# A change to a kernel

A Trainium2 kernel in raw Bass. Each change is traced through the code before it is run; then its result is given, and at the end why.

## The inputs

From the reference program:

~~~python
D_MODEL = 1024
BATCH = 1
SEQ = 512
DEPTH = 1
DEC_BATCH = 1
DEC_SEQ = 1024
PAST_LEN = 128
HEAD_DIM = 64
HQ_A = 8
HKV_A = 2
H_B = 8
D_MIX = (HQ_A + H_B) * HEAD_DIM
SPLITS = (HQ_A * HEAD_DIM,
          HQ_A * HEAD_DIM + HKV_A * HEAD_DIM,
          HQ_A * HEAD_DIM + 2 * HKV_A * HEAD_DIM,
          HQ_A * HEAD_DIM + 2 * HKV_A * HEAD_DIM + H_B * HEAD_DIM,
          HQ_A * HEAD_DIM + 2 * HKV_A * HEAD_DIM + 2 * H_B * HEAD_DIM)
D_IN = HQ_A * HEAD_DIM + 2 * HKV_A * HEAD_DIM + 3 * H_B * HEAD_DIM
WINDOW = 128
BLK = 128
ROPE_THETA = 500000.0
ROT_DIM = HEAD_DIM // 4
GRID_W = 64
NA_ROWS = 8
NA_COLS = 16
NA_QROWS = 2
N_COLBLK = GRID_W // NA_COLS
KEY_COLS = 2 * NA_COLS
N_EXPERTS = 16
CAP_FACTOR = 2
D_EXPERT = 2 * D_MODEL
RMS_EPS = 1e-6
NEG_INF = -1e30
kernel_name = "hymba_window_natten_ec_moe_encoder"
_drawn_inputs = setup_inputs
def setup_inputs(seed: int = 0) -> dict:
    key = jax.random.key(seed)
    ks = jax.random.split(key, 16)
    f32 = jnp.float32
    nrm = lambda k, shape, s: jax.random.normal(k, shape, f32) * s
    return {
        "x_prompt": nrm(ks[0], (BATCH, SEQ, D_MODEL), 1.0),
        "x_sample": nrm(ks[1], (DEC_BATCH, DEC_SEQ, D_MODEL), 1.0),
        "g_attn": 1.0 + nrm(ks[2], (DEPTH, D_MODEL), 0.01),
        "w_in": nrm(ks[3], (DEPTH, D_MODEL, D_IN), D_MODEL ** -0.5),
        "g_out_a": 1.0 + nrm(ks[4], (DEPTH, HQ_A * HEAD_DIM), 0.01),
        "g_out_b": 1.0 + nrm(ks[5], (DEPTH, H_B * HEAD_DIM), 0.01),
        "sink_a": nrm(ks[6], (DEPTH, HQ_A), 0.5),
        "rpb_b": nrm(ks[7], (DEPTH, H_B, 2 * NA_ROWS - 1, 2 * NA_COLS - 1), 0.1),
        "w_out": nrm(ks[8], (DEPTH, D_MIX, D_MODEL), D_MIX ** -0.5),
        "g_ffn": 1.0 + nrm(ks[9], (DEPTH, D_MODEL), 0.01),
        "w_router": nrm(ks[10], (DEPTH, D_MODEL, N_EXPERTS), D_MODEL ** -0.5),
        "w_gate": nrm(ks[11], (DEPTH, N_EXPERTS, D_MODEL, D_EXPERT), D_MODEL ** -0.5),
        "w_up": nrm(ks[12], (DEPTH, N_EXPERTS, D_MODEL, D_EXPERT), D_MODEL ** -0.5),
        "w_down": nrm(ks[13], (DEPTH, N_EXPERTS, D_EXPERT, D_MODEL), D_EXPERT ** -0.5),
        "g_final": 1.0 + nrm(ks[14], (D_MODEL,), 0.01),
    }
def setup_inputs(seed=0):
    import zlib
    import numpy as np
    out = dict(_drawn_inputs(seed))
    spreads = {}
    factors = {'g_attn': 3.62,
     'g_out_a': 7.271,
     'g_out_b': 17.638,
     'sink_a': 64.0,
     'g_ffn': 6.211,
     'g_final': 32.886}
    for name, (base, spread) in spreads.items():
        noise = np.random.default_rng([zlib.crc32(name.encode()), seed]).standard_normal(out[name].shape)
        drawn = base * np.exp(spread * noise) if base else spread * noise
        out[name] = __import__('jax').numpy.asarray(drawn.astype(out[name].dtype))
    for name, factor in factors.items():
        out[name] = (out[name] * factor).astype(out[name].dtype)
    return out
~~~

## The kernel

This version passes the check below. Parts that the changes do not touch are left out, as marked.

~~~python
import numpy as np
from contextlib import ExitStack
import concourse.bass as bass
from concourse import mybir
F32 = mybir.dt.float32
F32R = mybir.dt.float32r
BF16 = mybir.dt.bfloat16
U32 = mybir.dt.uint32
ACT = mybir.ActivationFunctionType
ALU = mybir.AluOpType
AX = mybir.AxisListType
P = 128
D = 1024
DT = D // P
S_TOK, P_TOK = 1024, 512
TOK = S_TOK + P_TOK
TILES = TOK // P
S_TILES = S_TOK // P
GROUP = 512
G_TILES = GROUP // P
GROUPS = TOK // GROUP
HD = 64
ROT_HALF = 8
GRID_W = 64
KEY_ROWS = 8
QA, KA, QB, KB = 4, 1, 4, 4
V_CHUNKS = 5
# ... lines 28 to 34 stand in the diff
EXPERTS = 16
DF = 2048
FT = DF // P
# ... lines 38 to 46 stand in the diff
def buffers(nc, ctx):
    def sb(name, shape, dt=F32):
        return ctx.enter_context(nc.sbuf_tensor(name, shape, dt))
    def ps(name, shape, dt=F32):
        return ctx.enter_context(nc.psum_tensor(name, shape, dt))
    def sem(name):
        return ctx.enter_context(nc.semaphore(name))
    return sb, ps, sem
def three_pass(nc, out, stationary, moving, first, last):
    (sh, sl), (mh, ml) = stationary, moving
    nc.tensor.matmul(out, sh, mh, start=first, stop=False)
    nc.tensor.matmul(out, sh, ml, start=False, stop=False)
    return nc.tensor.matmul(out, sl, mh, start=False, stop=last)
START = 1
REFINE = 6
def inverse_root(dve, step, done, ss, rt, tmp, out, scale):
    mean, sq, corr = tmp
    dve.reciprocal(out, rt).then_inc(step, 1)
    dve.tensor_scalar(mean, ss, scale, EPS, ALU.mult, ALU.add).then_inc(step, 1)
    dve.wait_ge(step, done + 2)
    dve.tensor_tensor(sq, out, out, ALU.mult).then_inc(step, 1)
    dve.wait_ge(step, done + 3)
    dve.tensor_tensor(corr, sq, mean, ALU.mult).then_inc(step, 1)
    dve.wait_ge(step, done + 4)
    dve.tensor_scalar(sq, corr, -0.5, 1.5, ALU.mult, ALU.add).then_inc(step, 1)
# ... lines 72 to 77 stand in the diff
        sb, ps, sem = buffers(nc, ctx)
        X_SLOTS, W_SLOTS, AHEAD = 2, 3, 2
        x = sb("pj_x", [P, X_SLOTS, D])
        xn = sb("pj_xn", [P, D])
# ... lines 82 to 95 stand in the diff
        cos = sb("pj_cos", [P, GROUP])
# ... lines 97 to 103 stand in the diff
        w_in = [sem(f"pj_w_in{i}") for i in range(W_SLOTS)]
        table_in = sem("pj_table_in")
        squared = sem("pj_squared")
        root = sem("pj_root")
        refined = sem("pj_refined")
        normed = sem("pj_normed")
        transposed = sem("pj_transposed")
        hi_x = sem("pj_hi_x")
        lo_x = sem("pj_lo_x")
        hi_w = sem("pj_hi_w")
# ... lines 114 to 298 stand in the diff
KEY_COL = [0, 8, 24, 32]
BIAS_STRIPS = [0, 1, 3]
NEAR_KEYS = 12 * K_COLS
V_ROWS = P // K_COLS
NEAR_ROWS = [(0, 0, 12), (8, 4, 12), (0, 0, 8)]
GRID_H = [16, 16, 8]
V_TILES = [(0, V_ROWS * i) for i in range(4)] + [(S_TOK, V_ROWS * i) for i in range(2)]
class Window:
    def __init__(self, tile, first_key, keys, mask_at):
        self.window = True
        self.tile, self.first_key, self.keys, self.mask_at = tile, first_key, keys, mask_at
class Near:
    def __init__(self, number, kind, strip):
        self.window = False
        self.number, self.kind, self.strip = number, kind, strip
        self.group = 0 if kind < 2 else S_TOK
# ... lines 315 to 323 stand in the diff
        for b in range(tiles):
            lo, hi = max(b - 1, 0), min(b + 1, tiles - 1)
            window.append(Window(first + b, first + lo, (hi - lo + 1) * P, (lo - b + 1) * P))
    near = [Near(3 * strip + kind, kind, strip) for strip in range(STRIPS) for kind in range(3)]
    lead = 2
    turns = [b for pair in zip(window[lead:], near) for b in pair]
    return window[:lead] + turns + near[len(window) - lead:]
def attend(nc, d, keep):
    ctx = ExitStack()
    with ctx:
        sb, ps, sem = buffers(nc, ctx)
        blocks = attention_blocks()
        units = [(b, pair, bi) for bi, b in enumerate(blocks) for pair in range(PAIRS)]
        N = len(units)
        window_units = [sum(x[0].window for x in units[:u]) for u in range(N)]
        near_start = {b.number: PAIRS * bi for bi, b in enumerate(blocks) if not b.window}
        PROBS, STATS, FLIPS, OUTS, BIASES, V_SLOTS = 6, 4, 6, 2, 3, 2 * len(V_TILES)
# ... lines 341 to 344 left out
        bias = sb("at_bias", [P, BIASES, 2 * PAIRS, NEAR_KEYS])
# ... lines 346 to 349 left out
        ident = sb("at_ident", [P, P])
# ... lines 351 to 359 left out
        out_ps = [ps(f"at_out{i}", [P, 512]) for i in range(OUTS)]
        v_ps = [ps(f"at_v{i}", [P, 512]) for i in range(2)]
        const_in = sem("at_const_in")
# ... lines 363 to 376 left out
        v_turned = sem("at_v_turned")
        v_copied = sem("at_v_copied")
# ... lines 379 to 383 left out
        def _(sp):
            def load_bias(n):
                b = blocks[near_start[n] // PAIRS]
                slot, strip = n % BIASES, BIAS_STRIPS.index(1 if b.strip == 2 else b.strip)
                sp.dma_start(bias[:, slot, :, 0:b.keys],
                             d["near_bias"][b.kind, strip][:, :, 0:b.keys]).then_inc(bias_in[slot], 16)
                sp.dma_start(mask[:, slot, 0:b.keys],
                             d["near_mask"][b.kind, b.strip][:, 0:b.keys]).then_inc(bias_in[slot], 16)
            sp.dma_start(ident[:], d["ident"]).then_inc(const_in, 16)
            sp.dma_start(band[:], d["band"]).then_inc(const_in, 16)
            sp.dma_start(sink[:], d["sink"]).then_inc(const_in, 16)
            for n in range(BIASES):
                load_bias(n)
            for bi, b in enumerate(blocks):
# ... lines 398 to 400 left out
                else:
                    rows = d["o_grid"][(b.group // GRID_W) + b.q_row:(b.group // GRID_W) + b.q_row + Q_ROWS,
                                       b.strip * Q_COLS:(b.strip + 1) * Q_COLS, 512:1024]
                    sp.dma_start(rows, o[:, bi % 2, :]).then_inc(stored[bi % 2], 16)
# ... lines 405 to 409 left out
        def _(pool):
            def mask_bias(n):
                slot, keys = n % BIASES, blocks[near_start[n] // PAIRS].keys
                pool.wait_ge(bias_in[slot], 32 * (n // BIASES + 1))
                pool.tensor_tensor(bias[:, slot, :, 0:keys], bias[:, slot, :, 0:keys],
                                   mask[:, slot, 0:keys].unsqueeze(1).broadcast_to([P, 2 * PAIRS, keys]),
                                   ALU.add).then_inc(masked, 1)
            def stage_v(n):
                strip, i = divmod(n, len(V_TILES))
                t0 = V_TILES[i][0] + V_TILES[i][1] * GRID_W
# ... lines 420 to 426 stand in the diff
            for u in range(N):
                for n in step_of:
                    if u == (step_of[n - 2] + 1 if n >= 2 else 0):
                        stage_v(n)
                for n in near_start:
                    if u == (near_start[n - BIASES] + PAIRS + 2 if n >= BIASES else len(V_TILES)):
# ... lines 433 to 438 left out
        def _(act):
            for u in range(N + 1):
                if u < N:
                    b, r = units[u][0], u % STATS
                    act.wait_ge(bounded, u + 1)
                    for h in range(2):
                        p = probs[:, (2 * u + h) % PROBS, 0:b.keys]
                        act.activation(p, p, ACT.Exp, bias=neg_top[:, r, h:h + 1],
                                       accum_out=sums[:, r, h:h + 1]).then_inc(exped, 1)
# ... lines 448 to 464 left out
        def _(dve):
# ... lines 466 to 468 left out
            for u in range(N + 2):
# ... lines 470 to 497 left out
                if 1 <= u < N + 1:
# ... lines 499 to 512 left out
                    dve.tensor_copy(flipped[:, (2 * v + 1) % FLIPS, 0:keys],
                                    flip_ps[1][:, 0:keys]).then_inc(copied[1], 1)
                if u >= 2:
# ... lines 516 to 521 left out
                    if b.window:
                        dst = o[:, bi % 2, :].rearrange("p (h c e) -> p h c e", h=2, c=PAIRS)[:, :, pair, :]
                    else:
                        dst = o[:, bi % 2, pair * P:(pair + 1) * P].rearrange("p (h e) -> p h e", h=2)
                    own = out_ps[v % OUTS][:, 0:2 * (P + HD)].rearrange("p (h x) -> p h x", h=2)[:, :, 0:HD]
                    dve.tensor_tensor(dst, own,
                                      rden[:, r, :].unsqueeze(2).broadcast_to([P, 2, HD]),
                                      ALU.mult).then_inc(scaled, 1)
        @block.tensor
        def _(pe):
            pe.wait_ge(const_in, 48)
            for u in range(N + 2):
                if u < N:
                    b, pair, bi = units[u]
                    for h in range(2):
                        if u >= 1:
# ... lines 538 to 550 stand in the diff
                    for h in range(2):
                        pe.wait_ge(exped, 2 * v + h + 1)
                        if v >= 1:
                            pe.wait_ge(copied[h], v)
                        for c in range(0, units[v][0].keys, P):
                            last = nc.tensor.transpose(flip_ps[h][:, c:c + P],
                                                       probs[:, (2 * v + h) % PROBS, c:c + P], ident[:])
                        last.then_inc(flipped_ps, 1)
                if u >= 2:
                    v = u - 2
                    b, pair, bi = units[v]
                    if not b.window and pair == 0:
                        pe.wait_ge(v_copied, len(V_TILES) * (b.strip + 1))
                    if v >= OUTS:
                        pe.wait_ge(scaled, v - OUTS + 1)
                    for h in range(2):
                        pe.wait_ge(copied[h], v + 1)
# ... lines 568 to 574 stand in the diff
                            last = nc.tensor.matmul(out_ps[v % OUTS][:, h * P:(h + 1) * P],
                                                    flipped[:, (2 * v + h) % FLIPS, i * P:(i + 1) * P],
                                                    values, start=i == 0, stop=i == tiles - 1)
                    last.then_inc(weighed, 1)
                if u in v_step:
                    n = v_step[u]
                    if n >= 2:
                        pe.wait_ge(v_copied, n - 1)
                    pe.wait_ge(v_staged, PAIRS * (n + 1))
                    for c in range(PAIRS):
                        last = nc.tensor.transpose(v_ps[n % 2][:, c * P:(c + 1) * P], v_stage[:, n % 2, c, :],
                                                   ident[:])
                    last.then_inc(v_turned, 1)
EARLY_ROUNDS = {TILES - 2: 2, TILES - 1: 3, TILES: 2}
def take_best(dve, route, steps, done, prompt, r):
    found, placed, dropped = steps
    first, width = (PROMPT_AT, P_TOK) if prompt else (0, S_TOK)
    part, c = slice(first, first + EXPERTS), slice(8 * r, 8 * r + 8)
    rows, other = (route.rows[part, i, 0:width] for i in (r % 2, 1 - r % 2))
    if done:
        dve.wait_ge(dropped, done)
    dve.max(route.best[part, c], rows).then_inc(found, 1)
    dve.wait_ge(found, done + 1)
    dve.max_index(route.at[part, c], route.best[part, c], rows).then_inc(placed, 1)
    dve.match_replace(other, route.best[part, c], rows, -2.0).then_inc(dropped, 1)
def mix(nc, d, route):
    ctx = ExitStack()
    with ctx:
        sb, ps, sem = buffers(nc, ctx)
        HALF = D // 2
        w = sb("mx_w", [P, DT, D])
        w_hi = sb("mx_w_hi", [P, DT, D], F32R)
        w_lo = sb("mx_w_lo", [P, DT, D], F32R)
# ... lines 608 to 610 left out
        ident = sb("mx_ident", [P, P])
        eps = sb("mx_eps", [P, 1])
# ... lines 613 to 620 left out
        junk = sb("mx_junk", [P, D], BF16)
        ss1, rt1, rs1 = (sb(f"mx_{n}1", [P, 2]) for n in ("ss", "rt", "rs"))
        ss2, rt2, rs2 = (sb(f"mx_{n}2", [P, 1]) for n in ("ss", "rt", "rs"))
# ... lines 624 to 626 left out
        bank = [ps(f"mx_ps{i}", [P, 512]) for i in range(8)]
        const_in = sem("mx_const_in")
        late_in = sem("mx_late_in")
        w_in = [sem(f"mx_w_in{i}") for i in range(DT)]
        ready = sem("mx_ready")
        o_in = [sem(f"mx_o_in{i}") for i in range(2)]
        x_in = [sem(f"mx_x_in{i}") for i in range(2)]
        hi_w, lo_w = sem("mx_hi_w"), sem("mx_lo_w")
        squared = sem("mx_squared")
        root1, root2 = sem("mx_root1"), sem("mx_root2")
        refined = sem("mx_refined")
# ... lines 638 to 878 left out
    def __init__(self, sem, at_f, bank):
        self.steps = [sem(f"ch_{n}") for n in ("found", "placed", "dropped")]
        self.floated, self.turned, self.done = sem("ch_floated"), sem("ch_turned"), sem("ch_done")
        self.at_f, self.bank = at_f, bank
    READY = 6
def choose(dve, route, ch):
    early = sum(EARLY_ROUNDS.values())
# ... lines 886 to 892 left out
    at, best = ch.bank
# ... lines 894 to 902 left out
    at, best = ch.bank
# ... lines 904 to 907 left out
WIDE = 512
# ... lines 909 to 911 left out
W_COLS = ROWS4 * WIDE
UP_CHUNKS = 4 * QUARTERS
W_CHUNKS = UP_CHUNKS + HALVES * FT // ROWS4
def experts(nc, d, route):
    ctx = ExitStack()
    with ctx:
        sb, ps, sem = buffers(nc, ctx)
        SLOTS, AHEAD = 4, 3
        w = sb("ex_w", [P, SLOTS, W_COLS])
        w_hi = sb("ex_w_hi", [P, SLOTS, W_COLS], F32R)
        w_lo = sb("ex_w_lo", [P, SLOTS, W_COLS], F32R)
        ident = sb("ex_ident", [P, P])
# ... lines 924 to 952 left out
        turn_ps = [ps(f"ex_turn_ps{i}", [P, WIDE]) for i in range(2)]
        y_ps = [down_ps, up_ps]
        ch = Choice(sem, sb("ch_at_f", [ROWS, S_CAP]), [down_ps[0], down_ps[1]])
        const_in = sem("ex_const_in")
        w_in = [sem(f"ex_w_in{i}") for i in range(SLOTS)]
        hi_w = sem("ex_hi_w")
        lo_w = sem("ex_lo_w")
        chunk_done = sem("ex_chunk_done")
# ... lines 961 to 965 left out
        x_turned, hi_x, lo_x = sem("ex_x_turned"), sem("ex_hi_x"), sem("ex_lo_x")
# ... lines 967 to 1040 left out
            def split(n0, c):
                act.wait_ge(w_in[c % SLOTS], n0 * (16 // SLOTS) + 16 * (c // SLOTS + 1))
                act.activation(w_hi[:, c % SLOTS, :], w[:, c % SLOTS, :], ACT.Copy).then_inc(hi_w, 1)
# ... lines 1044 to 1092 left out
            def split(n0, c):
                dve.wait_ge(hi_w, n0 + c + 1)
                dve.tensor_tensor(w_lo[:, c % SLOTS, :], w[:, c % SLOTS, :], w_hi[:, c % SLOTS, :].bitcast(F32),
                                  ALU.subtract).then_inc(lo_w, 1)
# ... lines 1097 to 1223 left out
def finish(nc, d):
    ctx = ExitStack()
    with ctx:
        sb, ps, sem = buffers(nc, ctx)
        gain = sb("fi_gain", [P, D])
        eps = sb("fi_eps", [P, 1])
        x = sb("fi_x", [P, TILES, D])
        junk = sb("fi_junk", [P, D], BF16)
        ss, rt, rs = (sb(f"fi_{n}", [P, TILES]) for n in ("ss", "rt", "rs"))
        tmp = sb("fi_tmp", [P, 3])
        const_in, eps_set = sem("fi_const_in"), sem("fi_eps_set")
        x_in = [sem(f"fi_x_in{t}") for t in range(TILES)]
        stored = sem("fi_stored")
        squared, root, refined, normed = sem("fi_squared"), sem("fi_root"), sem("fi_refined"), sem("fi_normed")
# ... lines 1238 to 1249 left out
        def _(pool):
            pool.memset(eps[:], EPS).then_inc(eps_set, 1)
        @block.scalar
        def _(act):
            act.wait_ge(eps_set, 1)
            for t in range(TILES):
                act.wait_ge(x_in[t], 16)
                act.wait_ge(squared, t)
                act.activation(junk[:], x[:, t, :], ACT.Square, accum_out=ss[:, t:t + 1]).then_inc(squared, 1)
                act.wait_ge(squared, t + 1)
                act.activation(rt[:, t:t + 1], ss[:, t:t + 1], ACT.Sqrt, bias=eps[:],
                               scale=1.0 / D).then_inc(root, 1)
        @block.vector
        def _(dve):
            dve.wait_ge(const_in, 16)
            for t in range(TILES):
                dve.wait_ge(root, t + 1)
                inverse_root(dve, refined, t * REFINE, ss[:, t:t + 1], rt[:, t:t + 1],
                             [tmp[:, i:i + 1] for i in range(3)], rs[:, t:t + 1], 1.0 / D)
                dve.scalar_tensor_tensor(out=x[:, t, :], in0=x[:, t, :], scalar=rs[:, t:t + 1],
                                         in1=gain[:], op0=ALU.mult, op1=ALU.mult).then_inc(normed, 1)
def program(nc, d):
    d["o"] = nc.dram_tensor("o_scratch", [TILES, P, D], F32, kind="Internal").ap()
    d["o_grid"] = d["o"].rearrange("t (r c) e -> (t r) c e", c=GRID_W)
    d["h"] = nc.dram_tensor("h_scratch", [TOK, D], F32, kind="Internal").ap()
    d["acc"] = nc.dram_tensor("acc_scratch", [TOK, D], F32, kind="Internal").ap()
    d["x_tiles"] = d["x"].rearrange("g t p e -> (g t) p e")
    d["h_tiles"] = d["h"].rearrange("(t p) e -> t p e", p=P)
    d["acc_tiles"] = d["acc"].rearrange("(t p) e -> t p e", p=P)
# ... lines 1279 to 1290 stand in the diff
        sb, _, _ = buffers(nc, outer)
        route = Route(
            rows=sb("rows", [PROMPT_AT + EXPERTS, 2, S_TOK]),
            best=sb("best", [PROMPT_AT + EXPERTS, S_CAP]),
            at=sb("best_at", [PROMPT_AT + EXPERTS, S_CAP], U32),
            gates=sb("gates", [P, 2, EXPERTS]),
            index=sb("index", [P, 2, EXPERTS + 1], U32),
# ... lines 1298 to 1301 left out
def columns():
# ... lines 1303 to 1308 left out
    out += [span(va0)] + [span(vb0 + P * c) for c in range(V_CHUNKS - 1)]
    return np.array(out)
def near_positions(kind, strip):
    q0, k0, _ = NEAR_ROWS[kind]
    q, k = np.arange(P)[:, None], np.arange(NEAR_KEYS)[None, :]
    return q0 + q // Q_COLS, Q_COLS * strip + q % Q_COLS, k0 + k // K_COLS, KEY_COL[strip] + k % K_COLS
def constants():
    c = {}
    inv = np.float32(500000.0) ** (-(np.arange(ROT_HALF, dtype=np.float32) * np.float32(2.0))
                                   / np.float32(2 * ROT_HALF))
# ... lines 1319 to 1337 stand in the diff
    for kind in range(len(NEAR_ROWS)):
        rows = GRID_H[kind]
        for strip in range(STRIPS):
            qr, qc, kr, kc = near_positions(kind, strip)
            rs, cs = np.clip(qr - 4, 0, rows - KEY_ROWS), np.clip(qc - 8, 0, GRID_W - 16)
            ok = (kr >= rs) & (kr < rs + KEY_ROWS) & (kc >= cs) & (kc < cs + 16)
            masks.append(np.where(ok, 0.0, NEG).astype(np.float32))
    c["near_mask"] = np.stack(masks).reshape(len(NEAR_ROWS), STRIPS, P, NEAR_KEYS)
    c["ident"] = np.eye(P, dtype=np.float32)
    return c
def layouts(i):
# ... lines 1349 to 1353 left out
    bias = []
    for kind in range(len(NEAR_ROWS)):
        for strip in BIAS_STRIPS:
# ... lines 1357 to 1391 left out
~~~

## The check

Each version is built for the chip and then run in the instruction-level simulator with its race detector on. The run must end, and the outputs must be finite and agree with the reference within bounds. A version can fail by a data race, a semaphore race, a deadlock, NaN or inf, wrong values, a read of memory that it has not written, or a refusal by the build. The simulator fills memory that was never written with NaN and refuses most reads of bytes that still belong to an earlier tile.

## Change 1, to the kernel above

~~~diff
--- before.py
+++ after.py
@@ -28,7 +28,7 @@
 ROTATED = QA + KA
 CHUNKS = QA + KA + QB + KB + V_CHUNKS
 FIRST_V = CHUNKS - V_CHUNKS
-AGAIN = [*range(ROTATED), FIRST_V]
+TURN = [p + ROT_HALF if p < ROT_HALF else p - ROT_HALF if p < 2 * ROT_HALF else p for p in range(32)]
 EPS = 1e-6
 SCALE = float(HD) ** -0.5
 NEG = -1e30
@@ -38,9 +38,24 @@
 S_CAP, P_CAP = 2 * S_TOK // EXPERTS, 2 * P_TOK // EXPERTS
 CAP = S_CAP + P_CAP
 PROMPT_AT = 32
+class Tokens:
+    def __init__(self, sample, prompt):
+        self.sample, self.prompt = sample, prompt
+    def at(self, rows, chunk, first, n):
+        if first < S_TOK:
+            return self.sample[rows, chunk, first:first + n]
+        return self.prompt[rows, chunk, first - S_TOK:first - S_TOK + n]
+class Values:
+    def __init__(self, sample, prompt):
+        self.sample, self.prompt = sample, prompt
+    def tiles(self, first, n):
+        if first < S_TILES:
+            return self.sample[:, first:first + n, :]
+        return self.prompt[:, first - S_TILES:first - S_TILES + n, :]
 class Heads:
-    def __init__(self, q, k, v, vt):
+    def __init__(self, q, k, v, vt, x1_hi, x1_lo):
         self.q, self.k, self.v, self.vt = q, k, v, vt
+        self.x1_hi, self.x1_lo = x1_hi, x1_lo
 class Route:
     def __init__(self, rows, best, at, gates, index):
         self.rows, self.best, self.at, self.gates, self.index = rows, best, at, gates, index
@@ -72,6 +87,7 @@
     dve.wait_ge(step, done + 5)
     dve.tensor_tensor(out, out, sq, ALU.mult).then_inc(step, 1)
     dve.wait_ge(step, done + 6)
+FIRST_PREP = [1 + 4 * t for t in range(G_TILES)]
 def project(nc, d, keep):
     ctx = ExitStack()
     with ctx:
@@ -82,14 +98,14 @@
         junk = sb("pj_junk", [P, D], BF16)
         gain = sb("pj_gain", [P, D])
         eps = sb("pj_eps", [P, 1])
-        ss = sb("pj_ss", [P, G_TILES])
-        rt = sb("pj_rt", [P, G_TILES])
-        rs = sb("pj_rs", [P, G_TILES])
+        ss = sb("pj_ss", [P, TILES])
+        rt = sb("pj_rt", [P, TILES])
+        rs = sb("pj_rs", [P, TILES])
         tmp = sb("pj_tmp", [P, 3])
         ident = sb("pj_ident", [P, P])
-        rot = sb("pj_rot", [P, P])
-        x_hi = sb("pj_x_hi", [P, DT, GROUP], F32R)
-        x_lo = sb("pj_x_lo", [P, DT, GROUP], F32R)
+        x0_hi = sb("pj_x0_hi", [P, DT, GROUP], F32R)
+        x0_lo = sb("pj_x0_lo", [P, DT, GROUP], F32R)
+        x_hi, x_lo = [x0_hi, keep.x1_hi, x0_hi], [x0_lo, keep.x1_lo, x0_lo]
         w = sb("pj_w", [P, W_SLOTS, D])
         w_hi = sb("pj_w_hi", [P, W_SLOTS, DT, P], F32R)
         w_lo = sb("pj_w_lo", [P, W_SLOTS, DT, P], F32R)
@@ -97,7 +113,9 @@
         sin = sb("pj_sin", [P, GROUP])
         raw = sb("pj_raw", [P, 2, GROUP])
         turned = sb("pj_turned", [P, GROUP])
-        bank = [ps(f"pj_ps{i}", [P, 512]) for i in range(8)]
+        turn_ps = [ps(f"pj_turn{i}", [P, 512]) for i in range(4)]
+        out_ps = [ps(f"pj_out{i}", [P, 512]) for i in range(2)]
+        v_ps = ps("pj_v", [P, 512])
         const_in = sem("pj_const_in")
         eps_set = sem("pj_eps_set")
         x_in = [sem(f"pj_x_in{i}") for i in range(X_SLOTS)]
@@ -114,185 +132,218 @@
         lo_w = sem("pj_lo_w")
         chunk_done = sem("pj_chunk_done")
         taken = sem("pj_taken")
-        swapped = sem("pj_swapped")
+        shuffled = sem("pj_shuffled")
         rotated = sem("pj_rotated")
         again_done = sem("pj_again_done")
+        v_turned = sem("pj_v_turned")
+        v_copied = sem("pj_v_copied")
         block = ctx.enter_context(nc.Block())
+        N = GROUPS * CHUNKS
+        def next_tile(i, after):
+            g, n = divmod(i, CHUNKS)
+            if g + 1 < GROUPS and n - after in FIRST_PREP:
+                return (g + 1) * G_TILES + FIRST_PREP.index(n - after)
+            return None
         @block.sync
         def _(sp):
-            for dst, src in ((gain, d["g_attn"]), (ident, d["ident"]), (rot, d["rot"])):
-                sp.dma_start(dst[:], src).then_inc(const_in, 16)
-            with sp.Fori(0, GROUPS) as g:
-                for t in range(X_SLOTS):
-                    sp.wait_ge(normed, g * G_TILES + t + 1)
-                    sp.dma_start(x[:, t % X_SLOTS, :], d["x"][g, t]).then_inc(x_in[t % X_SLOTS], 16)
-                for n in range(W_SLOTS):
-                    sp.wait_ge(lo_w, g * CHUNKS + n + 1)
-                    sp.dma_start(w[:, n % W_SLOTS, :], d["w_in"][n]).then_inc(w_in[n % W_SLOTS], 16)
-                for t in range(X_SLOTS, G_TILES):
-                    sp.wait_ge(normed, g * G_TILES + t + 1)
-                    sp.dma_start(x[:, t % X_SLOTS, :], d["x"][g, t]).then_inc(x_in[t % X_SLOTS], 16)
-                sp.wait_ge(again_done, g * len(AGAIN) + 2)
+            def load_x(t):
+                if t >= X_SLOTS:
+                    sp.wait_ge(normed, t - X_SLOTS + 1)
+                sp.dma_start(x[:, t % X_SLOTS, :], d["x"][t // G_TILES, t % G_TILES]).then_inc(x_in[t % X_SLOTS], 16)
+            def load_w(i):
+                if i >= W_SLOTS:
+                    sp.wait_ge(lo_w, i - W_SLOTS + 1)
+                sp.dma_start(w[:, i % W_SLOTS, :], d["w_in"][i % CHUNKS]).then_inc(w_in[i % W_SLOTS], 16)
+            def load_tables(g):
+                if g:
+                    sp.wait_ge(again_done, g * ROTATED)
                 sp.dma_start(cos[:], d["cos"][g]).then_inc(table_in, 16)
                 sp.dma_start(sin[:], d["sin"][g]).then_inc(table_in, 16)
-                for n in range(W_SLOTS, CHUNKS):
-                    sp.wait_ge(lo_w, g * CHUNKS + n + 1)
-                    sp.dma_start(w[:, n % W_SLOTS, :], d["w_in"][n]).then_inc(w_in[n % W_SLOTS], 16)
+            load_x(0)
+            sp.dma_start(gain[:], d["g_attn"]).then_inc(const_in, 16)
+            sp.dma_start(ident[:], d["ident"]).then_inc(const_in, 16)
+            load_x(1)
+            load_w(0)
+            load_w(1)
+            load_x(2)
+            load_w(2)
+            load_x(3)
+            load_tables(0)
+            for i in range(N):
+                g, n = divmod(i, CHUNKS)
+                if i + W_SLOTS < N:
+                    load_w(i + W_SLOTS)
+                if next_tile(i, -1) is not None:
+                    load_x(next_tile(i, -1))
+                if n == ROTATED + 3 and g + 1 < GROUPS:
+                    load_tables(g + 1)
         @block.gpsimd
         def _(pool):
             pool.memset(eps[:], EPS).then_inc(eps_set, 1)
         @block.scalar
         def _(act):
+            def split(i):
+                act.wait_ge(w_in[i % W_SLOTS], 16 * (i // W_SLOTS + 1))
+                if i >= W_SLOTS:
+                    act.wait_ge(chunk_done, i - W_SLOTS + 1)
+                act.activation(w_hi[:, i % W_SLOTS, :, :].rearrange("p j c -> p (j c)"),
+                               w[:, i % W_SLOTS, :], ACT.Copy).then_inc(hi_w, 1)
+            def measure(t):
+                act.wait_ge(x_in[t % X_SLOTS], 16 * (t // X_SLOTS + 1))
+                if t:
+                    act.wait_ge(squared, t)
+                act.activation(junk[:], x[:, t % X_SLOTS, :], ACT.Square,
+                               accum_out=ss[:, t:t + 1]).then_inc(squared, 1)
+                act.wait_ge(squared, t + 1)
+                act.activation(rt[:, t:t + 1], ss[:, t:t + 1], ACT.Sqrt, bias=eps[:, 0:1],
+                               scale=1.0 / D).then_inc(root, 1)
+            def high(t):
+                g, c = t // G_TILES, t % G_TILES * P
+                for h in range(2):
+                    act.wait_ge(transposed, 2 * t + h + 1)
+                    act.activation(x_hi[g][:, 4 * h:4 * h + 4, c:c + P],
+                                   turn_ps[2 * (t % 2) + h][:].rearrange("p (j c) -> p j c", j=4),
+                                   ACT.Copy).then_inc(hi_x, 1)
             act.wait_ge(eps_set, 1)
-            act.sem_inc(taken, 2)
-            act.sem_inc(squared, START)
-            with act.Fori(0, GROUPS) as g:
-                def split(n):
-                    act.wait_ge(w_in[n % W_SLOTS], g * (16 * CHUNKS // W_SLOTS) + 16 * (n // W_SLOTS + 1))
-                    act.activation(w_hi[:, n % W_SLOTS, :, :].rearrange("p j c -> p (j c)"),
-                                   w[:, n % W_SLOTS, :], ACT.Copy).then_inc(hi_w, 1)
-                for t in range(G_TILES):
-                    act.wait_ge(x_in[t % X_SLOTS], g * (16 * G_TILES // X_SLOTS) + 16 * (t // X_SLOTS + 1))
-                    act.wait_ge(squared, g * G_TILES + t + START)
-                    act.activation(junk[:], x[:, t % X_SLOTS, :], ACT.Square,
-                                   accum_out=ss[:, t:t + 1]).then_inc(squared, 1)
-                    act.wait_ge(squared, g * G_TILES + t + 1 + START)
-                    act.activation(rt[:, t:t + 1], ss[:, t:t + 1], ACT.Sqrt, bias=eps[:, 0:1],
-                                   scale=1.0 / D).then_inc(root, 1)
-                    if t == 1:
-                        split(0)
-                    if t == 2:
-                        split(1)
-                for t in range(G_TILES):
-                    for h in range(2):
-                        act.wait_ge(transposed, g * (2 * G_TILES) + 2 * t + h + 1 + START)
-                        act.activation(x_hi[:, 4 * h:4 * h + 4, t * P:(t + 1) * P],
-                                       bank[2 * (t % 2) + h][:].rearrange("p (j c) -> p j c", j=4),
-                                       ACT.Copy).then_inc(hi_x, 1)
-                for n in range(CHUNKS + 1):
-                    if n > 0:
-                        act.wait_ge(chunk_done, g * CHUNKS + n)
-                    if n + AHEAD < CHUNKS and n + AHEAD >= 2:
-                        split(n + AHEAD)
-                    if n == 0:
-                        continue
-                    q = n - 1
-                    src = bank[4 + q % 2][:]
-                    if q in AGAIN:
-                        m = AGAIN.index(q)
-                        act.wait_ge(again_done, g * len(AGAIN) + m + 1)
-                        act.activation(raw[:, m % 2, :], src, ACT.Copy,
+            measure(0)
+            measure(1)
+            split(0)
+            measure(2)
+            high(0)
+            split(1)
+            measure(3)
+            for t in range(1, G_TILES):
+                high(t)
+            for i in range(N + 1):
+                if 0 < i:
+                    act.wait_ge(chunk_done, i)
+                    g, q = divmod(i - 1, CHUNKS)
+                    src, t0 = out_ps[(i - 1) % 2][:], g * GROUP
+                    if q < ROTATED or q == FIRST_V:
+                        slot = (q if q < ROTATED else ROTATED) % 2
+                        if q < ROTATED and g * ROTATED + q >= 2:
+                            act.wait_ge(again_done, g * ROTATED + q - 1)
+                        elif q == FIRST_V:
+                            act.wait_ge(again_done, (g + 1) * ROTATED)
+                        act.activation(raw[:, slot, :], src, ACT.Copy,
                                        scale=SCALE if q < QA else 1.0).then_inc(taken, 1)
                     elif q < ROTATED + QB:
-                        dst = keep.q[:, QA + q - ROTATED, bass.ds(g * GROUP, GROUP)]
+                        dst = keep.q.at(slice(0, P), QA + q - ROTATED, t0, GROUP)
                         act.activation(dst.rearrange("p (s r c) -> p r s c", s=STRIPS, r=Q_ROWS),
                                        src.rearrange("p (r s c) -> p r s c", s=STRIPS, r=Q_ROWS),
                                        ACT.Copy, scale=SCALE).then_inc(taken, 1)
                     elif q < FIRST_V:
-                        act.activation(keep.k[:, KA + q - ROTATED - QB, bass.ds(g * GROUP, GROUP)], src,
+                        act.activation(keep.k.at(slice(0, P), KA + q - ROTATED - QB, t0, GROUP), src,
                                        ACT.Copy).then_inc(taken, 1)
                     else:
-                        act.activation(keep.vt[:, q - FIRST_V - 1, bass.ds(g * GROUP, GROUP)], src,
+                        act.activation(keep.vt.at(slice(0, P), q - FIRST_V - 1, t0, GROUP), src,
                                        ACT.Copy).then_inc(taken, 1)
+                if i + AHEAD < N:
+                    split(i + AHEAD)
+                if next_tile(i, 0) is not None:
+                    measure(next_tile(i, 0))
+                if next_tile(i, 3) is not None:
+                    high(next_tile(i, 3))
         @block.vector
         def _(dve):
-            dve.wait_ge(const_in, 48)
-            dve.sem_inc(normed, X_SLOTS)
-            dve.sem_inc(lo_w, W_SLOTS)
-            dve.sem_inc(again_done, 2)
-            dve.sem_inc(transposed, START)
-            with dve.Fori(0, GROUPS) as g:
-                def split(n):
-                    dve.wait_ge(hi_w, g * CHUNKS + n + 1)
-                    dve.tensor_tensor(w_lo[:, n % W_SLOTS, :, :].rearrange("p j c -> p (j c)"),
-                                      w[:, n % W_SLOTS, :],
-                                      w_hi[:, n % W_SLOTS, :, :].rearrange("p j c -> p (j c)").bitcast(F32),
-                                      ALU.subtract).then_inc(lo_w, 1)
-                def norm(t):
-                    dve.wait_ge(root, g * G_TILES + t + 1)
-                    inverse_root(dve, refined, (g * G_TILES + t) * REFINE, ss[:, t:t + 1], rt[:, t:t + 1],
-                                 [tmp[:, i:i + 1] for i in range(3)], rs[:, t:t + 1], 1.0 / D)
-                    dve.wait_ge(transposed, g * (2 * G_TILES) + 2 * t + START)
-                    dve.scalar_tensor_tensor(out=xn[:], in0=x[:, t % X_SLOTS, :], scalar=rs[:, t:t + 1],
-                                             in1=gain[:], op0=ALU.mult, op1=ALU.mult).then_inc(normed, 1)
-                def low(t):
-                    for h in range(2):
-                        dve.wait_ge(hi_x, g * (2 * G_TILES) + 2 * t + h + 1)
-                        dst = x_lo[:, 4 * h:4 * h + 4, t * P:(t + 1) * P]
-                        dve.tensor_tensor(dst, bank[2 * (t % 2) + h][:].rearrange("p (j c) -> p j c", j=4),
-                                          x_hi[:, 4 * h:4 * h + 4, t * P:(t + 1) * P].bitcast(F32),
-                                          ALU.subtract).then_inc(lo_x, 1)
-                norm(0)
-                norm(1)
-                split(0)
-                norm(2)
-                low(0)
-                split(1)
-                norm(3)
-                for t in range(1, G_TILES):
-                    low(t)
-                for n in range(CHUNKS + 2):
-                    if n + AHEAD < CHUNKS:
-                        split(n + AHEAD)
-                    q = n - 2
-                    if q not in AGAIN:
-                        continue
-                    m = AGAIN.index(q)
-                    again = bank[6 + m % 2][:]
+            def split(i):
+                dve.wait_ge(hi_w, i + 1)
+                dve.tensor_tensor(w_lo[:, i % W_SLOTS, :, :].rearrange("p j c -> p (j c)"),
+                                  w[:, i % W_SLOTS, :],
+                                  w_hi[:, i % W_SLOTS, :, :].rearrange("p j c -> p (j c)").bitcast(F32),
+                                  ALU.subtract).then_inc(lo_w, 1)
+            def norm(t):
+                dve.wait_ge(root, t + 1)
+                inverse_root(dve, refined, t * REFINE, ss[:, t:t + 1], rt[:, t:t + 1],
+                             [tmp[:, i:i + 1] for i in range(3)], rs[:, t:t + 1], 1.0 / D)
+                if t:
+                    dve.wait_ge(transposed, 2 * t)
+                dve.scalar_tensor_tensor(out=xn[:], in0=x[:, t % X_SLOTS, :], scalar=rs[:, t:t + 1],
+                                         in1=gain[:], op0=ALU.mult, op1=ALU.mult).then_inc(normed, 1)
+            def low(t):
+                g, c = t // G_TILES, t % G_TILES * P
+                for h in range(2):
+                    dve.wait_ge(hi_x, 2 * t + h + 1)
+                    dve.tensor_tensor(x_lo[g][:, 4 * h:4 * h + 4, c:c + P],
+                                      turn_ps[2 * (t % 2) + h][:].rearrange("p (j c) -> p j c", j=4),
+                                      x_hi[g][:, 4 * h:4 * h + 4, c:c + P].bitcast(F32),
+                                      ALU.subtract).then_inc(lo_x, 1)
+            dve.wait_ge(const_in, 32)
+            norm(0)
+            norm(1)
+            split(0)
+            norm(2)
+            low(0)
+            split(1)
+            norm(3)
+            for t in range(1, G_TILES):
+                low(t)
+            for i in range(N + 2):
+                if i + AHEAD < N:
+                    split(i + AHEAD)
+                g, q = divmod(i - 1, CHUNKS)
+                if i > 0 and q < ROTATED and g < GROUPS:
+                    r = g * ROTATED + q
+                    mine = raw[:, q % 2, :]
+                    dve.wait_ge(taken, i)
+                    dve.stream_shuffle(turned[:], mine, TURN).then_inc(shuffled, 1)
                     if q == 0:
                         dve.wait_ge(table_in, g * 32 + 32)
-                    dve.wait_ge(swapped, g * len(AGAIN) + m + 1)
-                    if q < ROTATED:
-                        dve.tensor_tensor(turned[:], again, sin[:], ALU.mult).then_inc(rotated, 1)
-                        dve.tensor_tensor(raw[:, m % 2, :], raw[:, m % 2, :], cos[:],
-                                          ALU.mult).then_inc(rotated, 1)
-                        dve.wait_ge(rotated, g * (2 * ROTATED) + 2 * q + 2)
-                        dst = (keep.q[:, q, bass.ds(g * GROUP, GROUP)] if q < QA
-                               else keep.k[:, 0, bass.ds(g * GROUP, GROUP)])
-                        dve.tensor_tensor(dst, raw[:, m % 2, :], turned[:], ALU.add).then_inc(again_done, 1)
-                        dve.wait_ge(again_done, g * len(AGAIN) + m + 3)
-                    else:
-                        dve.tensor_copy(keep.v[:, bass.ds(g * G_TILES, G_TILES), :],
-                                        again.rearrange("p (t c) -> p t c", t=G_TILES)).then_inc(again_done, 1)
+                    dve.wait_ge(shuffled, r + 1)
+                    dve.tensor_tensor(turned[:], turned[:], sin[:], ALU.mult).then_inc(rotated, 1)
+                    dve.tensor_tensor(mine, mine, cos[:], ALU.mult).then_inc(rotated, 1)
+                    dve.wait_ge(rotated, 2 * r + 2)
+                    dst = (keep.q.at(slice(0, P), q, g * GROUP, GROUP) if q < QA
+                           else keep.k.at(slice(0, P), 0, g * GROUP, GROUP))
+                    dve.tensor_tensor(dst, mine, turned[:], ALU.add).then_inc(again_done, 1)
+                    dve.wait_ge(again_done, r + 1)
+                g, q = divmod(i - 2, CHUNKS)
+                if q == FIRST_V and g < GROUPS:
+                    dve.wait_ge(v_turned, g + 1)
+                    dve.tensor_copy(keep.v.tiles(g * G_TILES, G_TILES), v_ps[:].rearrange("p (t c) -> p t c", t=G_TILES)).then_inc(v_copied, 1)
+                if next_tile(i, 1) is not None:
+                    norm(next_tile(i, 1))
+                if next_tile(i, 3) is not None:
+                    low(next_tile(i, 3))
         @block.tensor
         def _(pe):
-            pe.wait_ge(const_in, 48)
-            with pe.Fori(0, GROUPS) as g:
-                for t in range(G_TILES):
-                    pe.wait_ge(normed, g * G_TILES + t + 1 + X_SLOTS)
-                    for h in range(2):
-                        if t >= 2:
-                            pe.wait_ge(lo_x, g * (2 * G_TILES) + 2 * (t - 2) + h + 1)
-                        for j in range(4):
-                            c0 = (4 * h + j) * P
-                            last = nc.tensor.transpose(bank[2 * (t % 2) + h][:, j * P:(j + 1) * P],
-                                                       xn[:, c0:c0 + P], ident[:])
-                        last.then_inc(transposed, 1)
-                for n in range(CHUNKS + 1):
-                    if n < CHUNKS:
-                        pe.wait_ge(lo_w, g * CHUNKS + n + 1 + W_SLOTS)
-                        pe.wait_ge(taken, g * CHUNKS + n + 1)
-                        if n == 0:
-                            pe.wait_ge(lo_x, (g + 1) * (2 * G_TILES))
-                        s = n % W_SLOTS
-                        for j in range(DT):
-                            last = three_pass(nc, bank[4 + n % 2][:], (w_hi[:, s, j, :], w_lo[:, s, j, :]),
-                                              (x_hi[:, j, :], x_lo[:, j, :]), j == 0, j == DT - 1)
-                        last.then_inc(chunk_done, 1)
-                    q = n - 1
-                    if q not in AGAIN:
-                        continue
-                    m = AGAIN.index(q)
-                    pe.wait_ge(taken, g * CHUNKS + q + 3)
-                    pe.wait_ge(again_done, g * len(AGAIN) + m + 1)
-                    if q < ROTATED:
-                        last = nc.tensor.matmul(bank[6 + m % 2][:], rot[:], raw[:, m % 2, :], start=True,
-                                                stop=True)
-                    else:
-                        for t in range(G_TILES):
-                            c = slice(t * P, (t + 1) * P)
-                            last = nc.tensor.transpose(bank[6 + m % 2][:, c], raw[:, m % 2, c], ident[:])
-                    last.then_inc(swapped, 1)
+            def turn(t):
+                pe.wait_ge(normed, t + 1)
+                for h in range(2):
+                    if t >= 2:
+                        pe.wait_ge(lo_x, 2 * (t - 2) + h + 1)
+                    for j in range(4):
+                        c0 = (4 * h + j) * P
+                        last = nc.tensor.transpose(turn_ps[2 * (t % 2) + h][:, j * P:(j + 1) * P],
+                                                   xn[:, c0:c0 + P], ident[:])
+                    last.then_inc(transposed, 1)
+            pe.wait_ge(const_in, 32)
+            for t in range(G_TILES):
+                turn(t)
+            for i in range(N + 1):
+                g, n = divmod(i, CHUNKS)
+                if i < N:
+                    pe.wait_ge(lo_w, i + 1)
+                    if i >= 2:
+                        pe.wait_ge(taken, i - 1)
+                    if n == 0:
+                        pe.wait_ge(lo_x, (g + 1) * (2 * G_TILES))
+                    s = i % W_SLOTS
+                    for j in range(DT):
+                        last = three_pass(nc, out_ps[i % 2][:], (w_hi[:, s, j, :], w_lo[:, s, j, :]),
+                                          (x_hi[g][:, j, :], x_lo[g][:, j, :]), j == 0, j == DT - 1)
+                    last.then_inc(chunk_done, 1)
+                g, q = divmod(i - 1, CHUNKS)
+                if q == FIRST_V:
+                    pe.wait_ge(taken, i)
+                    if g:
+                        pe.wait_ge(v_copied, g)
+                    for t in range(G_TILES):
+                        c = slice(t * P, (t + 1) * P)
+                        last = nc.tensor.transpose(v_ps[:, c], raw[:, ROTATED % 2, c], ident[:])
+                    last.then_inc(v_turned, 1)
+                if next_tile(i, 2) is not None:
+                    turn(next_tile(i, 2))
 WINDOW_KEYS = 3 * P
 PAIRS = 4
 STRIPS, Q_ROWS, Q_COLS, K_COLS = 4, 8, 16, 32
@@ -315,9 +366,6 @@
         self.q_row, self.k_row, rows = NEAR_ROWS[kind]
         self.keys = rows * K_COLS
         self.v_tiles = [V_TILES.index((self.group, self.k_row + V_ROWS * i)) for i in range(self.keys // P)]
-    def grid(self, x, row, rows, col, cols):
-        t0 = self.group + row * GRID_W
-        return x[:, t0:t0 + rows * GRID_W].rearrange("p (r c) -> p r c", c=GRID_W)[:, :, col:col + cols]
 def attention_blocks():
     window = []
     for first, tiles in ((0, S_TILES), (S_TILES, TILES - S_TILES)):
@@ -420,7 +468,7 @@
                 if n >= 2:
                     pool.wait_ge(v_turned, n - 1)
                 for c in range(PAIRS):
-                    src = keep.vt[:, c, t0:t0 + V_ROWS * GRID_W].rearrange("p (r c) -> p r c", c=GRID_W)
+                    src = keep.vt.at(slice(0, P), c, t0, V_ROWS * GRID_W).rearrange("p (r c) -> p r c", c=GRID_W)
                     pool.tensor_copy(v_stage[:, n % 2, c, :].rearrange("p (r c) -> p r c", c=K_COLS),
                                      src[:, :, KEY_COL[strip]:KEY_COL[strip] + K_COLS]).then_inc(v_staged, 1)
             step_of = {n: u for u, n in v_step.items()}
@@ -538,13 +586,13 @@
                             pe.wait_ge(added, 2 * (u - 1) + h + 1)
                         rows = slice(h * HD, (h + 1) * HD)
                         if b.window:
-                            q = keep.q[rows, pair, b.tile * P:(b.tile + 1) * P]
-                            k = keep.k[rows, 0, b.first_key * P:b.first_key * P + b.keys]
+                            q = keep.q.at(rows, pair, b.tile * P, P)
+                            k = keep.k.at(rows, 0, b.first_key * P, b.keys)
                         else:
                             q0 = b.kind * GROUP + b.strip * P
-                            q = keep.q[rows, QA + pair, q0:q0 + P]
-                            k = b.grid(keep.k[rows, KA + pair, :], b.k_row, b.keys // K_COLS,
-                                       KEY_COL[b.strip], K_COLS)
+                            q = keep.q.at(rows, QA + pair, q0, P)
+                            k_rows = keep.k.at(rows, KA + pair, b.group + b.k_row * GRID_W, b.keys // K_COLS * GRID_W)
+                            k = k_rows.rearrange("p (r c) -> p r c", c=GRID_W)[:, :, KEY_COL[b.strip]:KEY_COL[b.strip] + K_COLS]
                         nc.tensor.matmul(score[h][:, 0:b.keys], q, k, start=True, stop=True).then_inc(scored, 1)
                 if 1 <= u < N + 1:
                     v = u - 1
@@ -568,7 +616,7 @@
                         tiles = b.keys // P
                         for i in range(tiles):
                             if b.window:
-                                values = keep.v[:, b.first_key + i, :]
+                                values = keep.v.tiles(b.first_key + i, 1)[:, 0, :]
                             else:
                                 slot = (len(V_TILES) * b.strip + b.v_tiles[i]) % V_SLOTS
                                 values = v_near[:, slot, pair * P:(pair + 1) * P]
@@ -1279,12 +1327,15 @@
     d["out_tiles"] = d["out"].rearrange("(t p) e -> t p e", p=P)
     with ExitStack() as outer:
         sb, _, _ = buffers(nc, outer)
-        keep = Heads(
-            q=sb("q", [P, QA + QB, TOK]),
-            k=sb("k", [P, KA + KB, TOK]),
-            v=sb("v", [P, TILES, P]),
-            vt=sb("vt", [P, V_CHUNKS - 1, TOK]),
-        )
+        q_s, k_s = sb("q_s", [P, QA + QB, S_TOK]), sb("k_s", [P, KA + KB, S_TOK])
+        v_s, vt_s = sb("v_s", [P, S_TILES, P]), sb("vt_s", [P, V_CHUNKS - 1, S_TOK])
+        with ExitStack() as early:
+            early_sb, _, _ = buffers(nc, early)
+            x1_hi = early_sb("x1_hi", [P, DT, GROUP], F32R)
+            x1_lo = early_sb("x1_lo", [P, DT, GROUP], F32R)
+        q_p, k_p = sb("q_p", [P, QA + QB, P_TOK]), sb("k_p", [P, KA + KB, P_TOK])
+        v_p, vt_p = sb("v_p", [P, TILES - S_TILES, P]), sb("vt_p", [P, V_CHUNKS - 1, P_TOK])
+        keep = Heads(Tokens(q_s, q_p), Tokens(k_s, k_p), Values(v_s, v_p), Tokens(vt_s, vt_p), x1_hi, x1_lo)
         project(nc, d, keep)
         attend(nc, d, keep)
     with ExitStack() as outer:
@@ -1319,19 +1370,13 @@
     ang = (np.arange(S_TOK, dtype=np.float32)[:, None] * inv[None, :]).astype(np.float32)
     cos = np.ones((P, S_TOK), np.float32)
     sin = np.zeros((P, S_TOK), np.float32)
-    rot = np.zeros((P, P), np.float32)
     for p in range(P):
         dd = p % HD
         if dd < 2 * ROT_HALF:
             cos[p] = np.cos(ang[:, dd % ROT_HALF])
-            sin[p] = np.sin(ang[:, dd % ROT_HALF])
-            if dd < ROT_HALF:
-                rot[p + ROT_HALF, p] = -1.0
-            else:
-                rot[p - ROT_HALF, p] = 1.0
+            sin[p] = np.sin(ang[:, dd % ROT_HALF]) * (-1.0 if dd < ROT_HALF else 1.0)
     c["cos"] = np.stack([cos[:, 0:512], cos[:, 512:1024], cos[:, 0:512]])
     c["sin"] = np.stack([sin[:, 0:512], sin[:, 512:1024], sin[:, 0:512]])
-    c["rot"] = rot
     i, j = np.arange(P)[:, None], np.arange(3 * P)[None, :]
     c["band"] = np.where(np.abs(j - P - i) <= P, 0.0, NEG).astype(np.float32)
     masks = []
~~~

### Trace

1. Hunks in order.
- `AGAIN` goes; `TURN` is a 32-entry permutation.
- `Tokens`, `Values` split sample and prompt storage; `Heads` gains `x1_hi`, `x1_lo`.
- `FIRST_PREP` = [1, 5, 9, 13].
- `ss`, `rt`, `rs` widen to 12 columns; `rot` goes; `x_hi`, `x_lo` become lists [x0, x1, x0].
- PSUM: four `turn_ps`, two `out_ps`, one `v_ps`.
- `swapped` becomes `shuffled`; `v_turned`, `v_copied` are new; all engines unroll over N = 3 × 18 = 54, and the initial `sem_inc` lines go.
- `grid` goes; attend reads through `.at` and `.tiles`.
- `program`: `x1_*` is allocated in a scope that closes before `q_p`, `k_p`, `v_p`, `vt_p`.
- The sign of `rot` moves into `sin`.

2. Constants. ROTATED = 5, CHUNKS = 18, FIRST_V = 13. Tile 4 + k is loaded at n = FIRST_PREP[k] − 1, measured at n = 1, 5, 9, 13, normed one later, turned two later, split high and low three later (last n = 16).

3. Space. Project gains `x0` 32 KiB while `x1` 32 KiB lies under the prompt tensors (16 + 10 + 2 + 8 = 36 KiB); `rot` leaves. Keep is 108 KiB, as before. Growth is 64 + 32 bytes minus 512. PSUM uses seven banks.

4. The alias. If freed bytes are reused, `q_p` (16 KiB) lies on `x1_hi`, and `k_p`, `v_p` and the first 4 KiB of `vt_p` lie on `x1_lo`. Can a prompt write meet an `x1` access? `x1` is written for tiles 4–7 during group 0 and read by PE at i = 18..35. The first prompt write is DVE at i = 37 (g = 2, q = 0), behind `dve.wait_ge(taken, i)`; taken = 37 follows `act.wait_ge(chunk_done, 37)`, beyond chunk 35. ACT's own prompt writes follow `chunk_done` ≥ 42. `low(7)` reads `x1_hi` before `lo_x` = 16, awaited by PE at i = 18. No `x1` read follows a prompt write, and every prompt byte is written under its own name before attend. Whether the builder accepts a tensor used after its scope closes, the Trainium skill does not say.

5. `x0` reuse. `high(8)` stands at i = 22, after `chunk_done` ≥ 22, so the group-0 reads (chunks 0–17) are complete. `low(8)` follows `hi_x` ≥ 17, which carries that order.

6. `x` slots. Tile 4 loads at i = 0 behind `normed` ≥ 3, the norm of tile 2 in slot 0. Tile 11 loads at i = 30 behind `normed` ≥ 10. `measure(t)` waits 16·(t//2 + 1), one DMA in flight per slot. `xn` is rewritten behind `transposed` ≥ 2t; `turn(t)` for t ≥ 2 waits for `lo_x` of tile t − 2, which followed `hi_x`, so the bank is free.

7. Weights. `load_w(i)` waits `lo_w` ≥ i − 2, which implies both readers of chunk i − 3. ACT `split(i)` waits `chunk_done` ≥ i − 2; DVE's `w_lo` write inherits it through `hi_w`. PE chunk i waits `lo_w` ≥ i + 1 and `taken` ≥ i − 1, the copy of chunk i − 2 from the same bank.

8. Cycles? Prologue: SP `load_x(2)` needs norm(0), `load_x(3)` needs norm(1), which needs `turn(0)`; all available. ACT `high(0)` needs only `turn(0)`. Steady state: ACT trip i waits on chunk i − 1, which needs DVE `split(i − 1)` from trip i − 3. `high` at trip 4 needs `turn(4)` at PE trip 3, which needs norm at DVE trip 2, measure at ACT trip 1. ACT trip 3 waits `again_done` ≥ 1 from DVE trip 1, which needs `table_in`; `load_tables(0)` precedes the SP loop. At i = 16 `low(7)` gives `lo_x` = 16 before PE i = 18. Each wait points to an earlier trip.

9. Tables. `load_tables(1)` waits `again_done` ≥ 5, the last add of group 0, which followed `rotated` = 10 and therefore all `sin` and `cos` reads. DVE needs `table_in` 32g + 32; the next pair is issued only after group g's adds, so counts cannot mix.

10. Rotation on DVE. The shuffle reads `mine` after `taken` ≥ i. `dve.wait_ge(shuffled, r + 1)` precedes both multiplies, the add waits `rotated` ≥ 2r + 2, and `again_done` ≥ r + 1 closes the next write to `turned`. Values: `TURN` swaps 0–7 with 8–15 and is its own inverse. Old: out[p] = −in[p + 8]·sin for dd < 8, +in[p − 8]·sin for 8 ≤ dd < 16; the new `sin` carries those signs. In quadrants 1 and 3 (dd 32–63) `sin` is 0 and the shuffled values are finite. All operands are fp32 SBUF from partition 0.

11. `raw` slots, writer against DVE. Slot is q % 2; the V chunk uses slot 1. For r = g·5 + q ≥ 2 ACT waits `again_done` ≥ r − 1, the add of r − 2. Within a group that is the same slot. At g = 1, q = 0 (r = 5) slot 0 was last read by r = 4, needing 5, yet the wait is 4; the earlier `act.wait_ge(again_done, (g + 1) * ROTATED)` at q = 13 of group 0 already observed 5, which closes it. That same wait covers the V write over r = 3.

12. `raw` slot 1, writer against PE. At PE trip i = 14 the transposes read `raw[:, 1]` and increment `v_turned`. ACT next writes slot 1 at g = 1, q = 1, trip i = 20, with no wait on `v_turned`. The old code covered this through `again_done`, which the V copy incremented; the new copy increments `v_copied`. Is there another chain? ACT waits `chunk_done` ≥ 20, raised by matmuls issued after the transposes; the Trainium skill, "PSUM — Partial Sum Buffer", states that matmuls start and complete in program order, and a PE transpose is a matmul. An explicit chain also exists: DVE trip 15 waits `v_turned` ≥ 1, then issues `split(18)` at trip 16, raising `lo_w` to 19; PE chunk 18 waits for that and raises `chunk_done` to 19, which ACT observes. Group 1 repeats it: trip 33, `split(36)`, ACT trip 38.

13. `v_ps`. PE waits `v_copied` ≥ g; DVE reads after `v_turned` ≥ g + 1. For small i `divmod(-1, 18)` gives q = 17 and `divmod(-2, 18)` q = 16, neither equal to 13, so no spurious trip runs. At DVE i = 55, g = 3 fails `g < GROUPS`.

14. Attend indices. Window keys stay inside their sequence: tile 7 spans 768..1024, tile 8 maps to prompt offset 0. Near kind 1: row 4, 12 rows, tokens 256..1024; kind 2: 1024 maps to prompt 0..512, `q0` = 1024 + 128·strip. `stage_v` ends at 768 + 256 and prompt 256 + 256. All lie in bounds.

15. Weighing. No wait is unmet and no unordered pair was found. The riskiest new access is the write of `q_p` over `x1_hi` at DVE trip 37, closed by `dve.wait_ge(taken, i)`; next is the `raw` slot 1 rewrite, closed through `v_turned`, `lo_w` and `chunk_done`. The remaining doubt is the builder's handling of the closed scope. The forecast is a pass.

Verdict before the run: it passes the check (chance of passing: 77 in 100).

### Result

The version passed the check. It also gave the right result on a Trainium2 chip.

## Why change 1 passed

A near version read memory that it had not written, or went out of bounds:

~~~text
RuntimeError: Attempt to read data for sbuf tensor pj_turned (id: 34) accessed memory that's uninitialized
~~~

From that version to this one:

~~~diff
--- before.py
+++ after.py
@@ -287,5 +287,5 @@
                     mine = raw[:, q % 2, :]
                     dve.wait_ge(taken, i)
-                    dve.stream_shuffle(mine, turned[:], TURN).then_inc(shuffled, 1)
+                    dve.stream_shuffle(turned[:], mine, TURN).then_inc(shuffled, 1)
                     if q == 0:
                         dve.wait_ge(table_in, g * 32 + 32)
~~~

The rotation depends on who first writes `turned`. The old code filled it with `dve.tensor_tensor(turned[:], again, sin[:], ALU.mult)`. The new multiply, `dve.tensor_tensor(turned[:], turned[:], sin[:], ALU.mult)`, works in place, so `dve.stream_shuffle(turned[:], mine, TURN)` is the one instruction that fills the buffer before it is read.

The rule is that, for most reads, bytes must be written under their name before the first read; it comes from the check's description and the message. That the destination is the first argument follows from the two runs.

The near version wrote `stream_shuffle(mine, turned[:], TURN)`. There `turned` is the source, and at DVE trip `i` = 1 nothing has written it. The message names `pj_turned` as uninitialized but no instruction; the shuffle is likely the reader, being the first access to that tensor in the code. On a chip it would overwrite the projected chunk in `raw` with stale bytes (not run).

In the passing order, `dve.wait_ge(taken, i)` puts the shuffle after ACT's copy into `raw`, and `dve.wait_ge(shuffled, r + 1)` holds both multiplies behind it. The other exposed place, `q_p` possibly lying over `x1_hi`, is closed by the same `taken` wait: trip 37 follows `chunk_done` 37, past chunk 35, the last reader of `x1`.

The trace in hindsight. The forecast was right. Steps 4, 10 and 12 decided it, and their counts recompute. Step 1, "all engines unroll over N", is too wide: the `gpsimd` block is still the single `pool.memset`.

Step 3, "Project gains `x0` 32 KiB", is false: `x0_hi` and `x0_lo` replace `x_hi` and `x_lo` of the same 32 KiB, a gain of 0. Step 8, "Each wait points to an earlier trip", is false: `dve.wait_ge(taken, i)` is met by ACT's trip `i`, the same trip; no cycle arises, as that copy waits on earlier trips.

Step 10 assumed the shuffle's operand order, though its signature is not printed, and never named the first writer of `turned`. Step 4 guessed the overlap layout. The runs settle the operand order and that the build accepts `x1_hi` and `x1_lo` after their scope closes; the layout stays unshown.

To carry over. When a change turns a scratch buffer's first write into an in-place operation and adds a new instruction to fill it, check that the buffer stands in that instruction's destination position and that the in-place reader waits on it.
